# A change to a kernel

A Trainium2 kernel in raw Bass. Each change is traced through the code before it is run; then its result is given, and at the end why.

## The inputs

From the reference program:

~~~python
D_MODEL = 1024
BATCH = 1
SEQ = 512
DEPTH = 1
D_MIX = 2 * D_MODEL
SSD_INNER = D_MIX // 2
SSD_HEAD_DIM = 64
SSD_HEADS = SSD_INNER // SSD_HEAD_DIM
SSD_GROUPS = 2
SSD_HEADS_PER_GROUP = SSD_HEADS // SSD_GROUPS
SSD_STATE = 128
CONV_WIDTH = 4
CONV_DIM = SSD_INNER + 2 * SSD_GROUPS * SSD_STATE
CHUNK = 128
POOL_WINDOWS = (2, 4, 8, 16)
POOL_WIDTH = D_MIX - SSD_INNER
POOL_GROUP_DIM = POOL_WIDTH // len(POOL_WINDOWS)
IN_PROJ_DIM = SSD_INNER + CONV_DIM + SSD_HEADS + POOL_WIDTH
MEM_LEN = 256
XATTN_HEADS = 4
XATTN_HEAD_DIM = D_MODEL // XATTN_HEADS
D_FF = int(math.ceil((8 * D_MODEL / 3) / 256) * 256)
EPS = 1e-6
DEPTH_2 = 2
CHUNK_2 = 64
Q_BLOCK = 128
N_MIXERS = 2
HEAD_DIM = 128
N_MEM = 256
MEM_HEADS = 4
MEM_WIDTH = MEM_HEADS * HEAD_DIM
MIX_WIDTH = 2 * D_MODEL
CONV_WIDTH_2 = MIX_WIDTH - MEM_WIDTH
CONV_KERNEL = 31
ATT_HEADS = (MIX_WIDTH - MEM_WIDTH) // HEAD_DIM
ATT_WIDTH = ATT_HEADS * HEAD_DIM
IDX_HEADS = 8
IDX_DIM = 64
TOPK_MAX = 256
NEG = -1e30
def setup_inputs(seed=0):
    out = dict(first_inputs(seed))
    for name, value in second_inputs(seed + 1).items():
        if name != "x":
            out[name + "_2"] = value
    return out
def setup_inputs(seed=0):
    import zlib
    import numpy as np
    out = dict(_drawn_inputs(seed))
    spreads = {}
    factors = {'conv_b': 2.897,
     'd_skip': 5.67,
     'ssd_norm': 4.102,
     'pool_scale': 4.26,
     'xattn_norm': 8.0,
     'mem_norm': 8.0,
     'ffn_norm': 3.824,
     'mem_2': 3.003,
     'mem_ln_g_2': 8.0,
     'mem_ln_b_2': 8.0,
     'a_conv_b_2': 8.0,
     'a_ln_g_2': 5.576,
     'a_ln_b_2': 8.0,
     'a_w_mkv_2': 3.614,
     'a_post_b_2': 4.059,
     'b_w_mkv_2': 4.921,
     'b_post_b_2': 5.681}
    for name, (base, spread) in spreads.items():
        noise = np.random.default_rng([zlib.crc32(name.encode()), seed]).standard_normal(out[name].shape)
        drawn = base * np.exp(spread * noise) if base else spread * noise
        out[name] = __import__('jax').numpy.asarray(drawn.astype(out[name].dtype))
    for name, factor in factors.items():
        out[name] = (out[name] * factor).astype(out[name].dtype)
    return out
~~~

## The kernel

This version passes the check below. Parts that the changes do not touch are left out, as marked.

~~~python
from contextlib import ExitStack
import numpy as np
import concourse.bass as bass
from concourse import mybir
ALU = mybir.AluOpType
ACT = mybir.ActivationFunctionType
AX = mybir.AxisListType
F32 = mybir.dt.float32
F32R = mybir.dt.float32r
P = 128
D = 1024
DT = D // P
T = 512
# ... lines 14 to 16 left out
KT = 8
# ... lines 18 to 49 left out
    at, n = {}, 0
    for name, size in sizes:
        at[name] = n
# ... lines 53 to 76 left out
UNITS = [x for s in SLOT_UNITS for x in s]
# ... lines 78 to 86 left out
TASKS, N_TASKS = plan(
# ... lines 88 to 91 left out
    + [("mem2", 4), ("stat2", 1)]
    + [("s1_0", 2), ("s1_1", 2)] + [t for m in range(TT) for t in [(f"pT1_{m}", 2)] + ([(f"s1_{m + 2}", 2)] if m < TT - 2 else [])]
# ... lines 94 to 100 stand in the diff
        more = min((4 if j % 2 == 0 else 3) if j >= 4 else 0, len(CONV_POOL) * TAPS - n)
        plan_.append(range(n, n + more))
        n += more
    assert n == len(CONV_POOL) * TAPS
    return plan_
TAPS_AFTER = taps_after()
# ... lines 107 to 112 stand in the diff
    for i in range(N_TASKS):
        if i == TASKS["stat4"] + 1:
# ... lines 115 to 119 left out
        if i == CONV_FROM:
            CONV_BEFORE.extend(uses[2:])
# ... lines 122 to 130 stand in the diff
                    uses[q] += 1
        BANK.append(b)
# ... lines 133 to 135 left out
PARAM_SETS = [
# ... lines 137 to 139 left out
    [("mem_ln_g", "mem_ln_g_2", 8), ("mem_ln_b", "mem_ln_b_2", 8), ("a_conv_b", "a_conv_b_2", 12),
     ("a_ln_g", "a_ln_g_2", 12), ("a_ln_b", "a_ln_b_2", 12), ("a_post_g", "a_post_g_2", 8),
     ("a_post_b", "a_post_b_2", 8), ("b_post_g", "b_post_g_2", 8), ("b_post_b", "b_post_b_2", 8)],
] + [[(f"a_conv_w{i}", "a_conv_w_2", 124)] for i in range(3)]
SET_ROWS = [sum(r for _, _, r in s) for s in PARAM_SETS]
COL = {}
# ... lines 146 to 148 left out
        COL[_n] = _c
        _c += _r
N_COLS = _c
def program(nc, A, out):
    with ExitStack() as ctx:
        def sem(name):
            return ctx.enter_context(nc.semaphore(name))
        top = [nc.sbuf_base + 31 & ~31]
        ctx.enter_context(nc.sbuf_tensor("sbuf_map", [P, (nc.sbuf_usable_end - top[0]) // 4 - 16], F32))
        end = nc.sbuf_usable_end
        def at(name, shape, offset, dt=F32):
            return nc.alloc_sbuf_tensor_at(name, shape, dt, offset=offset)
# ... lines 161 to 165 left out
        KB = 1024
        hT = at("hT", [P, DT, T], region(16 * KB))
# ... lines 168 to 171 left out
        x_hi = at("x_hi", [P, DT, T], rX, F32R)
        x_lo = at("x_lo", [P, DT, T], region(16 * KB), F32R)
        rY = region(48 * KB)
# ... lines 175 to 179 left out
        rK = region(16 * KB)
# ... lines 181 to 187 left out
        ones = at("ones", [P, P], region(512))
        tri = at("tri", [P, P], region(512))
        cols = at("cols", [P, N_COLS], region(4 * N_COLS))
        eps = at("eps", [P, 2], region(8))
        bc = at("bc", [P, 3, HEADS], region(192))
        rSm = region(1856)
        rN = rS + 32 * KB
        rstd = at("rstd", [P, T], rN)
        mean = at("mean", [P, T], rN + 2 * KB)
# ... lines 197 to 284 left out
        isc = at("isc", [P, 9 * P], rY + 43 * KB)
        wi = at("wi", [P, TT, IH], rY + 43 * KB + 36 * P)
        m8 = at("m8", [P, 8], rY + 43 * KB + 36 * P + 128)
        dist = at("dist", [P, T], rN)
        rring = at("rring", [P, 2, T], rN + 2 * KB)
        pB2 = [at(f"pB2_{i}", [P, T], o) for i, o in enumerate((rN + 2 * KB, rN + 4 * KB, rN + 6 * KB, rY + 34 * KB))]
        pB = at("pB", [P, 4, T], rK)
        pTB = at("pTB", [P, TT, 4 * P], rY + 24 * KB)
        y0_hi = at("y0_hi", [P, 4, T], rY, F32R)
        y0_lo = at("y0_lo", [P, 4, T], rM, F32R)
        ym_hi = at("ym_hi", [P, MH_, T], rM + 8 * KB, F32R)
        ym_lo = at("ym_lo", [P, MH_, T], rK + 8 * KB, F32R)
# ... lines 297 to 302 stand in the diff
        def p_unit(u, i):
# ... lines 304 to 311 left out
        def a_parts(k):
            if k >= AH:
                return ya_hi[:, k - 8, :], ya_lo[:, k - AH, :]
            return (ya0_hi[:, k, :], ya_lo[:, 4 + k, :]) if k < 4 else (x_hi[:, k - 4, :], x_lo[:, k - 4, :])
# ... lines 316 to 322 left out
        t_bank = ctx.enter_context(nc.psum_tensor("t_bank", [P, 4, T], F32))
# ... lines 324 to 333 left out
        t_ready = sem("t_ready")
        t_free = [sem(f"t_free{i}") for i in range(4)]
        const_ready = sem("const_ready")
        dve_chain, act_chain, pool_chain = sem("dve_chain"), sem("act_chain"), sem("pool_chain")
        cols_ready = sem("cols_ready")
        mem1_sq, mem1_n, m1_hi, m1_lo = sem("mem1_sq"), sem("mem1_n"), sem("m1_hi"), sem("m1_lo")
        h_tile = sem("h_tile")
# ... lines 341 to 361 stand in the diff
        q_ready, mx_ready, e_ready, p_ready, pT_ready = sem("q_ready"), sem("mx_ready"), sem("e_ready"), sem("p_ready"), sem("pT_ready")
        o_hi, o_lo = sem("o_hi"), sem("o_lo")
        mem2_n, m2_hi, m2_lo, mvar = sem("mem2_n"), sem("m2_hi"), sem("m2_lo"), sem("mvar")
# ... lines 365 to 372 stand in the diff
        qm_ready, gate_ready = sem("qm_ready"), sem("gate_ready")
# ... lines 374 to 376 left out
        cn_ready, cs_ready, yf_ready, yf_hi, yf_lo = sem("cn_ready"), sem("cs_ready"), sem("yf_ready"), sem("yf_hi"), sem("yf_lo")
# ... lines 378 to 384 stand in the diff
        col = {n: (lambda c: (lambda k: cols[:, c + k:c + k + 1]))(c) for n, c in COL.items()}
        def w_cols(name, c0, k0=0):
            w = A[name][0]
            return lambda c: w[k0 * P:(k0 + KT) * P, bass.ds(c0 + c, WC)].rearrange("(k p) c -> p k c", p=P)
        def load_params(queue, s0, s1, done):
            for s in range(s0, s1):
                r = 0
                for name, arr, n in PARAM_SETS[s]:
                    if len(A[arr].shape) == 1:
                        v = A[arr].rearrange("(r c) -> r c", c=P)
                    elif len(A[arr].shape) == 2:
                        v = A[arr].rearrange("a (r c) -> (a r) c", c=P)
# ... lines 397 to 400 left out
                    queue.dma_start(p_rows[r:r + n, s, :], v).then_inc(done, 16)
# ... lines 402 to 404 left out
        def _(sp):
            def slot_free(j):
                sp.wait_ge(w_split, j - 1)
            def load(j, par, src, kt=KT, c=(0, WC)):
                h = kt // 2
                for a, b in ((0, h), (h, kt)):
                    sp.dma_start(w_raw[:, par, a:b, c[0]:c[1]], src[:, a:b, :]).then_inc(w_loaded[par], 16)
# ... lines 412 to 425 left out
            for m in range(TT):
                sp.dma_start(x_nat[:, m, :], A["x"][0][m * P:(m + 1) * P, :]).then_inc(in_x[m], 16)
# ... lines 428 to 435 left out
            sp.dma_start(mem1[:], A["mem"][0].rearrange("(m p) d -> p m d", p=P)).then_inc(in_mem1, 16)
            load_params(sp, 1, 5, in_small[1])
            for i, n in enumerate(("dt_bias", "a_log", "d_skip")):
                sp.dma_start(bc[:, i, :], A[n][0].partition_broadcast(P)).then_inc(in_bc, 16)
# ... lines 440 to 445 left out
            def broadcast_decays(c):
                src = acs_rows[c].rearrange("(k i) q -> k i q", i=2).partition_broadcast(P)
                dst = decays(c)
                for h in range(2):
                    sp.dma_start(dst[:, 4 * h:4 * h + 4], src[:, 4 * h:4 * h + 4]).then_inc(in_abc[c], 16)
            stream(JOBS["z"], 1, w_cols("w_in", Z0))
            sp.wait_ge(acs_moved, 1)
            sp.dma_start(acs_rows.rearrange("c h q -> h c q"), acsT[0:HEADS, :].rearrange("h (c q) -> h c q", c=CHUNKS)).then_inc(acs_out, 16)
            stream(JOBS["z"] + 1, 1, w_cols("w_in", Z0 + WC))
            sp.wait_ge(acs_out, 16)
# ... lines 456 to 461 left out
            sp.wait_ge(w_used, JOBS["z"] + 4)
            broadcast_decays(1)
            stream(JOBS["wo_pool"] + 1, 1, w_cols("w_out_mix", WC, 8))
            sp.wait_ge(t_ready, TASKS["ydiag0"] + 2)
            broadcast_decays(2)
            stream(JOBS["wo_pool"] + 2, 1, w_cols("w_out_mix", 2 * WC, 8))
            sp.wait_ge(y_ready, 2)
# ... lines 469 to 471 left out
            sp.wait_ge(y_ready, CHUNKS)
            sp.dma_start(mem2[:], A["mem_2"][0].rearrange("(m p) d -> p m d", p=P)).then_inc(in_mem2, 16)
# ... lines 474 to 478 left out
            sp.wait_ge(kv_ready, 1)
            sp.wait_ge(t_ready, TASKS[f"s1_{TT - 1}"] + 2)
            sp.dma_start(k_m[0][:], k_t[:]).then_inc(kv_moved, 16)
            sp.dma_start(v_m[0][:], v_t[:]).then_inc(kv_moved, 16)
            f0 = 0
            for c, n in enumerate(FF_CHUNKS):
                gu = A["w_gate_up"][0].rearrange("(k p) c -> p k c", p=P)
                base = JOBS[f"gu{c}"]
                with sp.Fori(0, n // 2) as t:
                    for i in range(2):
                        par = (base + i) % 2
                        slot_free(t * 2 + (base + i))
                        for h in range(2):
                            src = gu[:, :, bass.ds(t * (2 * P) + (h * D_FF + (f0 + i) * P), P)]
                            sp.dma_start(w_raw[:, par, :, h * P:(h + 1) * P], src).then_inc(w_loaded[par], 16)
# ... lines 494 to 504 left out
            with sp.Fori(0, GLU_1 // 2) as t:
                for i in range(2):
                    par = (base + i) % 2
                    slot_free(t * 2 + (base + i))
                    for h in range(2):
                        sp.dma_start(w_raw[:, par, :, h * P:(h + 1) * P], aw[:, :, bass.ds(t * (2 * P) + (h * CW + i * P), P)]).then_inc(w_loaded[par], 16)
            stream(JOBS["a_qm"], 2, w_cols("a_w_in_2", 2 * CW))
            for i in range(GLU_1, CT_):
                j = JOBS["a_glu2"] + i - GLU_1
                slot_free(j)
                for h in range(2):
                    c = h * CW + i * P
                    sp.dma_start(w_raw[:, j % 2, :, h * P:(h + 1) * P], aw[:, :, c:c + P]).then_inc(w_loaded[j % 2], 16)
# ... lines 518 to 520 left out
            def out_halves(base, w):
                for i in range(4):
                    j = base + i
                    slot_free(j)
                    for h, r0 in enumerate((AH, 0)):
                        src = w[r0 * P:(r0 + 4) * P, i * WC:(i + 1) * WC].rearrange("(k p) c -> p k c", p=P)
                        sp.dma_start(w_raw[:, j % 2, 4 * h:4 * h + 4, :], src).then_inc(w_loaded[j % 2], 16)
# ... lines 528 to 530 left out
            bw = A["b_w_in_2"][0].rearrange("(k p) c -> p k c", p=P)
            j = JOBS["b_k"]
            slot_free(j)
            for n, (c0, src, w) in enumerate(((0, int(o[1]), P), (P, int(o[4]), ID), (P + ID, int(o[4]), ID))):
                sp.dma_start(w_raw[:, j % 2, :, c0:c0 + w], bw[:, :, src:src + w]).then_inc(w_loaded[j % 2], 16)
            j = JOBS["b_v"]
            slot_free(j)
            for n, (c0, src, w) in enumerate(((0, int(o[2]), P), (P, int(o[5]), IH))):
                sp.dma_start(w_raw[:, j % 2, :, c0:c0 + w], bw[:, :, src:src + w]).then_inc(w_loaded[j % 2], 16)
            stream(JOBS["b_qi"], 2, w_cols("b_w_in_2", int(o[3])))
            stream(JOBS["b_qm"], 2, w_cols("b_w_in_2", int(o[6])))
            stream(JOBS["b_q"], 6, w_cols("b_w_in_2", 0))
            stream(JOBS["b_gate"], 2, w_cols("b_w_in_2", int(o[7]) + AH * P))
# ... lines 544 to 552 stand in the diff
        @block.gpsimd
        def _(pool):
            pool_n = [0]
            def link(ins):
                pool_n[0] += 1
                ins.then_inc(pool_chain, 1)
                pool.wait_ge(pool_chain, pool_n[0])
# ... lines 560 to 562 left out
            link(nc.gpsimd.memset(ones[:], 1.0))
            link(nc.gpsimd.affine_select(out=tri[:], in_=ones[:], compare_op=ALU.is_ge, fill=0.0, base=0,
# ... lines 565 to 571 left out
            nc.gpsimd.memset(eps[:, 1:2], LN_EPS).then_inc(const_ready, 1)
            def split(par):
                nc.gpsimd.tensor_scalar(w_hi[:, par], w_raw[:, par], 1.0, 0.0, ALU.mult, ALU.add).then_inc(pool_chain, 1)
# ... lines 575 to 585 left out
            def front_hi(dst, src):
                pool_n[0] += 1
                nc.gpsimd.tensor_scalar(dst, src, 1.0, 0.0, ALU.mult, ALU.add).then_inc(pool_chain, 1)
                pool.wait_ge(pool_chain, pool_n[0])
            for j, (kind, i) in enumerate(FRONT):
# ... lines 591 to 597 left out
                if j in KV_BY_ACT:
                    pool.wait_ge(kv_rounded, KV_BY_ACT.index(j) + 1)
# ... lines 600 to 623 left out
            def tap(n):
# ... lines 625 to 629 left out
                if k in (1, 3):
                    if k == 1 and n > TAPS:
                        pool.wait_ge(pconv_done, n // TAPS)
                    nc.gpsimd.tensor_tensor(acc_k[:], prod[(n - 1) % 4][:], p[:], ALU.add).then_inc(tap_chain, 2)
                    return
                pool.wait_ge(tap_chain, n - 1)
                nc.gpsimd.tensor_tensor(acc_k[:], acc_k[:], p[:], ALU.add).then_inc(tap_chain, 1)
                if k == TAPS - 1:
                    pool.wait_ge(tap_chain, n + 1)
                    nc.gpsimd.tensor_tensor(hc[:, tile, HP:HP + T], pacc[0][:], pacc[1][:], ALU.add).then_inc(pconv_done, 1)
# ... lines 640 to 650 left out
                    job(t * 2 + i, i, t * 32 + 32, t * 2 + (i - 1))
            pool.wait_ge(mm_o, TT)
# ... lines 653 to 659 stand in the diff
            job(odd + 1, 1, 32 * (odd // 2) + 32, odd)
            with pool.Fori(odd // 2 + 1, N_JOBS // 2) as t:
# ... lines 662 to 667 stand in the diff
                pe.wait_ge(w_split, j + 1)
                if free is not None:
                    pe.wait_ge(g_free[par], free)
            def products_T(par, hi, lo, kt=KT, n=T, k0=0, x0=0, pair=None, w=None, between=None):
                pair = par if pair is None else pair
                wh, wl = (w_hi[:, par], w_lo[:, par]) if w is None else w
                for f in range(2):
                    for k in range(kt):
                        ws = slice(f * P, (f + 1) * P)
                        for q, (ww, xx) in enumerate(((wh, hi), (wh, lo), (wl, hi))):
                            xk = xx(x0 + k) if callable(xx) else xx[:, x0 + k, 0:n]
                            last = nc.tensor.matmul(g_bank[:, 2 * pair + f, 0:n], ww[:, k0 + k, ws], xk,
                                                    start=(k == 0 and q == 0), stop=(k == kt - 1 and q == 2))
                        if between is not None:
                            between(f * kt + k)
                return last
# ... lines 684 to 703 left out
            def jobs(base, n, work):
                def one(j, par, free):
                    slot(j, par, free)
                    work(par).then_inc(w_used, 1)
                if base < 2 or n < 4:
                    for i in range(n):
                        j = base + i
                        one(j, j % 2, j // 2 if j >= 2 else None)
                    return
                with pe.Fori(0, n // 2) as t:
                    for i in range(2):
                        one(t * 2 + (base + i), (base + i) % 2, t + (base + i) // 2)
                for i in range(n // 2 * 2, n):
                    one(base + i, (base + i) % 2, (base + i) // 2)
            def bank(i):
                if BEFORE[i]:
                    pe.wait_ge(t_free[BANK[i]], BEFORE[i])
                return t_bank[:, BANK[i], :]
# ... lines 722 to 731 left out
            def squares_sum(i, nth):
                b = bank(i)
                pe.wait_ge(sq_used, nth * (DT - 1))
                nc.tensor.matmul(b, ones[:], sq_sum[:], start=True, stop=True).then_inc(t_ready, 1)
# ... lines 736 to 738 left out
            nc.tensor.transpose(bank(TASKS["params0"])[:, 0:n], p_rows[0:n, 0, :], ident[0:n, 0:n]).then_inc(t_ready, 1)
# ... lines 740 to 745 left out
            def params_1():
                pe.wait_ge(in_small[1], 16 * sum(len(s) for s in PARAM_SETS[1:]))
# ... lines 748 to 753 left out
                nc.tensor.transpose(bank(TASKS["params1"] + 1)[:, 0:n], p_rows[0:n, 4, :], ident[0:n, 0:n]).then_inc(t_ready, 1)
# ... lines 755 to 785 left out
            for j, (kind, i) in enumerate(FRONT):
# ... lines 787 to 791 left out
                if i == 0 and kind == "xbc":
                    for k in range(KT):
# ... lines 794 to 797 left out
                        pe.wait_ge(nlo_ready, k + 1)
# ... lines 799 to 808 left out
                if kind == "kv1k":
                    products_T(j % 2, m_hi, m_lo, n=MEM, w=wts).then_inc(w_used, 1)
                elif kind == "kv1v":
                    products_nat(j % 2, m_hi, m_lo, MT, w=wts).then_inc(w_used, 1)
                else:
                    if i == 1:
                        products_T(j % 2, x_hi, x_lo, w=wts, between=turns).then_inc(w_used, 1)
                    else:
                        products_T(j % 2, x_hi, x_lo, w=wts).then_inc(w_used, 1)
# ... lines 818 to 865 left out
            for c in range(CHUNKS):
# ... lines 867 to 872 left out
                if c:
                    pe.wait_ge(prev_ready, c)
# ... lines 875 to 894 left out
            products_as_ready(JOBS["wo_ssd"], x_hi, x_lo, lambda k: pe.wait_ge(ys_lo, 8 * (CHUNKS - 1) + k + 1))
# ... lines 896 to 904 left out
            products_as_ready(JOBS["q1"], y_hi, y_lo, lambda k: pe.wait_ge(nlo_ready, DT + k + 1))
# ... lines 906 to 908 left out
            pe.wait_ge(v1_ready, 4)
# ... lines 910 to 944 left out
            products_as_ready(JOBS["gu0"], x_hi, x_lo, lambda k: pe.wait_ge(nlo_ready, 2 * DT + k + 1))
# ... lines 946 to 957 left out
            products_as_ready(JOBS["a_glu"], x_hi, x_lo, lambda k: pe.wait_ge(nlo_ready, 3 * DT + k + 1))
# ... lines 959 to 1000 left out
            for n, k in enumerate(CONV_POOL + CONV_DVE):
                if n >= len(CONV_POOL):
                    pe.wait_ge(conv_done, n - len(CONV_POOL) + 1)
# ... lines 1004 to 1007 left out
            def out_first(base, parts, lo0):
# ... lines 1009 to 1011 left out
                for k in range(KT):
                    pe.wait_ge(yf_lo, lo0 + k + 1)
                    for f in range(2):
                        ws = slice(f * P, (f + 1) * P)
                        for q, (ww, xx) in enumerate(((w_hi, hi), (w_hi, lo), (w_lo, hi))):
# ... lines 1017 to 1019 left out
                jobs(base + 1, 3, lambda par: products_T(par, hi, lo))
            out_first(JOBS["a_out"], a_parts, 0)
            products_as_ready(JOBS["a_out"] + 4, x_hi, x_lo, lambda k: pe.wait_ge(yf_lo, 8 + k + 1))
            def last_output_jobs(base, name, layer):
                ln, h0 = TASKS[f"ln_{name}"], 48 + 16 * layer + 8
                jobs(base + 5, 1, lambda par: products_T(par, x_hi, x_lo))
                b = bank(ln)
                pe.wait_ge(h_done, h0 + 2)
# ... lines 1028 to 1044 stand in the diff
                last.then_inc(t_ready, 1)
                b = bank(ln + 3)
                pe.wait_ge(ln_var, layer + 1)
# ... lines 1048 to 1053 stand in the diff
                    last = nc.tensor.matmul(b[:, m * P:(m + 1) * P], ltok[:, 2, m:m + 1].to_broadcast([P, P]), ident[:], start=True, stop=True)
                last.then_inc(t_ready, 1)
            last_output_jobs(JOBS["a_out"], "a", 0)
            products_as_ready(JOBS["b_k"], x_hi, x_lo, lambda k: pe.wait_ge(nlo_ready, 4 * DT + k + 1))
            jobs(JOBS["b_v"], 1, lambda par: products_nat(par, x_hi, x_lo, TT, n=P + IH))
            def indexer(g):
                for i in range(4 * g, 4 * g + 4):
# ... lines 1061 to 1063 left out
                    b = bank(TASKS[f"idx{g}"] + i % 4)
# ... lines 1065 to 1074 left out
            def logits(u):
                qb, hg = UNITS[u]
                per = 4 // logit_banks(u)
                pe.wait_ge(b_in, 3 + 2 * (hg + 1))
# ... lines 1079 to 1086 left out
            def values(u):
                qb = UNITS[u][0]
                b = bank(TASKS[f"bV{u}"])
                pe.wait_ge(uT_ready, sum(UNITS[x][0] + 1 for x in range(u + 1)))
# ... lines 1091 to 1118 left out
            products_as_ready(JOBS["b_out"] + 4, x_hi, x_lo, lambda k: pe.wait_ge(yf_lo, 24 + k + 1))
# ... lines 1120 to 1126 stand in the diff
                last.then_inc(t_ready, 1)
        @block.scalar
        def _(act):
            def copy(o, i, scale=1.0):
                return nc.scalar.activation(o, i, ACT.Copy, scale=scale)
            def ready(i):
                act.wait_ge(t_ready, i + 1)
                return t_bank[:, BANK[i], :]
# ... lines 1135 to 1137 left out
            def link(ins):
                act_n[0] += 1
                ins.then_inc(act_chain, 1)
                act.wait_ge(act_chain, act_n[0])
# ... lines 1142 to 1154 left out
            nc.scalar.activation(mstat[:, 12:16], mstat[:, 8:12], ACT.Sqrt, bias=eps[:, 0:1], scale=1.0 / D).then_inc(x_std, 1)
# ... lines 1156 to 1162 left out
            for k in range(DT):
                b = ready(TASKS["xn"] + k)
                copy(x_hi[:, k, :], b, col["mix_norm"](k)).then_inc(nhi_ready, 1)
# ... lines 1166 to 1169 left out
            nc.scalar.activation(mstat[:, 2:4], mstat[:, 0:2], ACT.Sqrt, bias=eps[:, 0:1], scale=1.0 / D).then_inc(mem1_sq, 1)
            def params_and_memory():
# ... lines 1172 to 1182 left out
                for i in range(4):
                    b = ready(TASKS["mem1"] + i)
                    for kk in range(2):
                        k = 2 * i + kk
                        copy(m_hi[:, k, :], b[:, kk * MEM:(kk + 1) * MEM], col["mem_norm"](k)).then_inc(m1_hi, 1)
                for k in range(DT):
                    i = TASKS["x"] + k
                    b = ready(i)
                    copy(hT[:, k, :], b).then_inc(h_tile, 1)
                    act.wait_ge(h_tile, k + 1)
                    act.nop().then_inc(t_free[BANK[i]], 1)
            def kv_round(j):
                if j in KV_BY_ACT:
                    act.wait_ge(w_loaded[j % 2], 32 * (j // 2 + 1))
                    nc.scalar.activation(kv_hi[KV_AT.index(j) % 2][:], w_raw[:, j % 2], ACT.Copy).then_inc(kv_rounded, 1)
# ... lines 1198 to 1201 left out
            def v1_evac(i):
# ... lines 1203 to 1206 left out
                act.nop().then_inc(v1_ready, 1)
# ... lines 1208 to 1275 left out
            act.wait_ge(ac_ready, 1)
            nc.scalar.activation(eacs[:], acs[:], ACT.Exp)
            nc.scalar.activation(dtd[:], dtd[:], ACT.Exp)
            nc.scalar.activation(cdec[:], cdec[:], ACT.Exp).then_inc(ac_exp, 1)
# ... lines 1280 to 1363 left out
            def exps1(m):
# ... lines 1365 to 1367 left out
                for q in range(2):
                    i = TASKS[f"s1_{m}"] + q
                    b = ready(i)
                    for s in range(2):
                        h = 2 * q + s
                        last = nc.scalar.activation(pr[:, m % 2, h, :], b[:, s * MEM:(s + 1) * MEM], ACT.Exp,
                                                    bias=sst[:, m, 1, h:h + 1], scale=1.0 / 16, accum_out=sst[:, m, 2, h:h + 1])
# ... lines 1375 to 1411 left out
            for k in range(DT):
# ... lines 1413 to 1415 left out
                copy(x_hi[:, k, :], b).then_inc(nhi_ready, 1)
# ... lines 1417 to 1440 left out
            def glu_sigmoid(j, i):
                act.wait_ge(w_used, j + 1)
                nc.scalar.activation(nring[:, i % 2, :], g_bank[:, 2 * (j % 2) + 1, :], ACT.Sigmoid).then_inc(glu_s, 1)
# ... lines 1444 to 1474 left out
            def mem_late(layer, n):
                if n < 8 and n % 2 == 0:
# ... lines 1477 to 1480 left out
                    for q in range(2):
                        i = TASKS[f"ms{layer}_{m}"] + q
                        b = ready(i)
                        for s in range(2):
                            h = 2 * q + s
                            last = nc.scalar.activation(prm[:, h, :], b[:, s * MEM:(s + 1) * MEM], ACT.Exp,
                                                        bias=mst[:, 4 * layer + m, 1, h:h + 1], scale=float(P) ** -0.5,
# ... lines 1488 to 1525 left out
            for k in range(CT_):
# ... lines 1527 to 1529 left out
                nc.scalar.activation(sqa[k % len(sqa)], hc[:, k, HP:HP + T], ACT.Square).then_inc(csq_ready, 1)
# ... lines 1531 to 1540 left out
            for k in range(CT_):
# ... lines 1542 to 1544 left out
                nc.scalar.activation(hc[:, k, HP:HP + T], hc[:, k, HP:HP + T], ACT.Silu, bias=col["a_ln_b"](k),
                                     scale=col["a_ln_g"](k)).then_inc(cs_ready, 1)
# ... lines 1547 to 1550 left out
            def layer_norm(name, layer, last_norm):
                ln = TASKS[f"ln_{name}"]
                for k in range(DT):
# ... lines 1554 to 1573 stand in the diff
            copy(kB[:], g_bank[:, 2 * (j % 2), :])
            link(copy(kiT[:], g_bank[:, 2 * (j % 2) + 1, :]))
# ... lines 1576 to 1610 left out
            def values(u):
                qb, hg = UNITS[u]
# ... lines 1613 to 1661 left out
                    mem_late(1, n + 1)
            act.wait_ge(w_used, JOBS["b_gate"] + 8)
# ... lines 1664 to 1673 stand in the diff
        def _(dve):
            v = nc.vector
            chain = [0]
            def link(ins, behind=0):
                ins.then_inc(dve_chain, 1)
                chain[0] = chain[0] + 1
                dve.wait_ge(dve_chain, chain[0] - behind)
            def done(ins, *signals):
                link(ins)
                for s in signals:
                    dve.nop().then_inc(s, 1)
            def ready(i):
                dve.wait_ge(t_ready, i + 1)
                return t_bank[:, BANK[i], :]
# ... lines 1688 to 1723 left out
            for k in range(DT):
                r = TASKS["xn"] + k
                b = ready(r)
                dve.wait_ge(nhi_ready, k + 1)
# ... lines 1728 to 1811 left out
            dve.wait_ge(ac_exp, 1)
# ... lines 1813 to 1820 left out
            def chunk_inputs(c):
# ... lines 1822 to 1827 left out
                ins.then_inc(xdt_ready, 1)
# ... lines 1829 to 2009 left out
            def final_lo(k):
                dve.wait_ge(nhi_ready, 3 * DT + k + 1)
# ... lines 2012 to 2016 left out
            for k in range(DT):
                dve.wait_ge(t_free[N4_BANK[k]], N4_BEFORE[k])
                v.scalar_tensor_tensor(t_bank[:, N4_BANK[k], :], hT[:, k, :], col["final_norm"](k), r4, ALU.mult, ALU.mult).then_inc(nt_ready, 1)
# ... lines 2020 to 2024 left out
            def gated(tile, i):
                par = (JOBS["a_glu"] + i) % 2
                dve.wait_ge(glu_s, tile + 1)
# ... lines 2028 to 2058 left out
            def mem_max(layer, m):
# ... lines 2060 to 2063 left out
                v.tensor_scalar(mst[:, 4 * layer + m, 1, :], mst[:, 4 * layer + m, 0, :], -float(P) ** -0.5, None, ALU.mult).then_inc(mm_max, 1)
# ... lines 2065 to 2091 left out
            for k in range(CT_):
                c = hc[:, k, HP:HP + T]
                v.tensor_tensor(c, c, mean[:], ALU.subtract).then_inc(cent_ready, 1)
# ... lines 2095 to 2129 left out
            for k in range(CT_ + 2):
                if k < CT_:
                    c = hc[:, k, HP:HP + T]
                    v.tensor_tensor(c, c, rstd[:], ALU.mult).then_inc(cn_ready, 1)
# ... lines 2134 to 2143 left out
            def layer_norm(name, layer, gain, bias, last_norm):
                ln, base = TASKS[f"ln_{name}"], JOBS[f"{name}_out"]
                sums = [t_bank[:, q, :] for q, _ in LN_SUMS[f"ln_{name}"]]
                def centre(k0, k1):
                    for k in range(k0, k1):
                        v.scalar_tensor_tensor(hT[:, k, :], ready(ln), -1.0 / (2 * P), hT[:, k, :], ALU.mult, ALU.add).then_inc(ln_cent, 1)
                def add_up(k0, k1):
                    for k in range(k0, k1):
                        dve.wait_ge(ln_cent, DT * layer + k + 1)
                        dve.wait_ge(ln_sq, DT * layer + k + 1)
                        for q, new, first in ((0, hT[:, k, :], hT[:, 0, :]), (1, nring[:, k % 2, :], nring[:, 0, :])):
                            ins = v.tensor_tensor(ln_s[:, q, :] if k == 5 else sums[q], first if k == 1 else sums[q], new, ALU.add)
                            if k == 5:
                                done(ins, ln_sums, t_free[LN_SUMS[f"ln_{name}"][q][0]])
# ... lines 2158 to 2163 stand in the diff
                add_up(1, 4)
                add_out(base, 6, 7)
# ... lines 2166 to 2168 left out
                centre(6, 8)
# ... lines 2170 to 2178 stand in the diff
                        done(v.reciprocal(ltok[:, 2, :], ltok[:, 1, :]), ln_rtok)
                    link(v.scalar_tensor_tensor(hT[:, k, :], d, -1.0 / D, hT[:, k, :], ALU.mult, ALU.add))
                dve.wait_ge(ln_d, layer + 1)
                dve.nop().then_inc(t_free[BANK[ln + 1]], 1)
                def lo_part(k):
                    dve.wait_ge(nhi_ready, 4 * DT + k + 1)
                    v.scalar_tensor_tensor(x_lo[:, k, :], hT[:, k, :], bias(k), x_hi[:, k, :].bitcast(F32),
                                           ALU.add, ALU.subtract).then_inc(nlo_ready, 1)
                for k in range(DT):
# ... lines 2188 to 2203 stand in the diff
            link(v.tensor_scalar(dist[:], dist_i[:], 0.0, None, ALU.add))
# ... lines 2205 to 2208 left out
            def accumulate(g):
                for i in range(4 * g, 4 * g + 4):
# ... lines 2211 to 2214 left out
                    if h == 0:
                        ins = v.tensor_scalar(sc, r, wi[:, qb, h:h + 1], 0.0, ALU.mult, ALU.add)
# ... lines 2217 to 2232 left out
            def unit(u):
                qb, hg = UNITS[u]
# ... lines 2235 to 2298 left out
            for k in range(4, AH):
# ... lines 2300 to 2308 stand in the diff
          "a_ln_b_2", "a_w_mkv_2", "a_w_out_2", "a_post_g_2", "a_post_b_2", "b_w_in_2", "b_w_mkv_2", "b_w_out_2",
          "b_post_g_2", "b_post_b_2"]
def kernel(**inputs):
# ... lines 2312 to 2318 left out
    out = nc.dram_tensor("out", (1, T, D), F32, kind="ExternalOutput").ap()
# ... lines 2320 to 2322 left out
~~~

## The check

Each version is built for the chip and then run in the instruction-level simulator with its race detector on. The run must end, and the outputs must be finite and agree with the reference within bounds. A version can fail by a data race, a semaphore race, a deadlock, NaN or inf, wrong values, a read of memory that it has not written, or a refusal by the build. The simulator fills memory that was never written with NaN and refuses most reads of bytes that still belong to an earlier tile.

## Change 1, to the kernel above

~~~diff
--- before.py
+++ after.py
@@ -94,7 +94,7 @@
     + [("pv1", 8), ("stat3", 1), ("stat4", 1)]
     + [t for n in range(9) for t in mem_early_tasks(0, n) + mem_late_tasks(0, n)] + [("a_mean", 1), ("a_var", 1), ("ln_a", 5)]
     + [(f"idx{g}", 4) for g in range(5)] + mem_late_tasks(1, 0) + [t for n in range(N_SLOTS) for t in slot_tasks(n)]
-    + [("ln_b", 5), ("out", 8)])
+    + [("ln_b", 4), ("out", 8)])
 def taps_after():
     n, plan_ = 0, []
     for j in range(JOBS["a_out"] - JOBS["a_glu"]):
@@ -107,6 +107,8 @@
 CONV_FROM, CONV_TO = TASKS["ms0_0"], TASKS["a_mean"]
 BANK, BEFORE, CONV_BEFORE = [], [], []
 LN_SUMS = {}
+OUT_BY_ACT = [0, 2, 4]
+GAIN_DVE = 5
 N4_BANK, N4_BEFORE = [], []
 def plan_banks():
     uses = [0] * 4
@@ -122,9 +124,9 @@
             uses[2] += 1
             uses[3] += 1
         b = i % 2 if CONV_FROM <= i < CONV_TO + 2 else i % 4
-        for name in ("ln_a", "ln_b"):
-            if TASKS[name] <= i < TASKS[name] + 5:
-                b = (TASKS[name] + (0, 3, 0, 1, 2)[i - TASKS[name]]) % 4
+        for name, n in (("ln_a", 5), ("ln_b", 4)):
+            if TASKS[name] <= i < TASKS[name] + n:
+                b = (TASKS[name] + (0, 3, 1, 2, 0)[i - TASKS[name]]) % 4
             if i == TASKS[name]:
                 LN_SUMS[name] = [((b + 1 + q) % 4, uses[(b + 1 + q) % 4]) for q in range(2)]
                 for q, _ in LN_SUMS[name]:
@@ -297,6 +299,9 @@
         onat = at("onat", [P, 8, T], rS + 8 * KB)
         ln_s = at("ln_s", [P, 2, T], rS)
         ltok = at("ltok", [P, 3, TT], rSm + 1152)
+        gneg = at("gneg", [P, DT], rSm + 1216)
+        hg = at("hg", [P, GAIN_DVE, T], rY + 24 * KB)
+        b_row = at("b_row", [P, D], rK)
         dist_i = at("dist_i", [P, T], rK, mybir.dt.int32)
         ast = at("ast", [P, 13, 3, 4], rSm)
         mst = at("mst", [P, 8, 4, MH_], rSm + 640)
@@ -341,21 +346,20 @@
         sq_ready, sq_used = sem("sq_ready"), sem("sq_used")
         std_ready = sem("std_ready")
         nt_ready, nhi_ready, nlo_ready = sem("nt_ready"), sem("nhi_ready"), sem("nlo_ready")
-        k1_ready, v1_ready = sem("k1_ready"), sem("v1_ready")
+        v1_ready = sem("v1_ready")
         raw_ready = sem("raw_ready")
         conv_ready, silu_ready = sem("conv_ready"), sem("silu_ready")
         xs_ready = sem("xs_ready")
         dt_moved = sem("dt_moved")
         dtx, sp_e, sp_l, adt_ready = sem("dtx"), sem("sp_e"), sem("sp_l"), sem("adt_ready")
-        ac_ready, ac_exp, small_ready = sem("ac_ready"), sem("ac_exp"), sem("small_ready")
+        ac_ready, ac_exp = sem("ac_ready"), sem("ac_exp")
         d_hi, d_lo, d_ready, pool_group = sem("d_hi"), sem("d_lo"), sem("d_ready"), sem("pool_group")
         mvar_root, m2_t = sem("mvar_root"), sem("m2_t")
         yp_hi, yp_lo = sem("yp_hi"), sem("yp_lo")
         zs_ready = sem("zs_ready")
         acs_moved, acs_out, in_abc, relu_d = sem("acs_moved"), sem("acs_out"), [sem(f"in_abc{c}") for c in range(CHUNKS)], sem("relu_d")
         seg_ready, m_ready = sem("seg_ready"), sem("m_ready")
-        cb_ready = sem("cb_ready")
-        xdt_ready, prev_ready, prev_used = sem("xdt_ready"), sem("prev_ready"), sem("prev_used")
+        xdt_ready, prev_ready = sem("xdt_ready"), sem("prev_ready")
         y_ready, ysq_ready, yr_ready, yn_ready = sem("y_ready"), sem("ysq_ready"), sem("yr_ready"), sem("yn_ready")
         ys_hi, ys_lo = sem("ys_hi"), sem("ys_lo")
         h_done = sem("h_done")
@@ -365,8 +369,7 @@
         sg_ready, ga_ready, ff_hi, ff_lo = sem("sg_ready"), sem("ga_ready"), sem("ff_hi"), sem("ff_lo")
         kv_ready, kv_moved, gs_ready = sem("kv_ready"), sem("kv_moved"), sem("gs_ready")
         out_done = [sem("out_done0"), sem("out_done1")]
-        kb_used = sem("kb_used")
-        glu_s, conv_done, pads_a = sem("glu_s"), sem("conv_done"), sem("pads_a")
+        glu_s, conv_done = sem("glu_s"), sem("conv_done")
         glu_done, a_hi, tap_chain, pconv_done = sem("glu_done"), sem("a_hi"), sem("tap_chain"), sem("pconv_done")
         a_prod = sem("a_prod")
         out_hi = sem("out_hi")
@@ -378,7 +381,8 @@
         b_in, dist_ready, qi_ready = sem("b_in"), sem("dist_ready"), sem("qi_ready")
         relu_ready, acc_done = sem("relu_ready"), sem("acc_done")
         um_ready, ue_ready, up_ready, uT_ready, uo_ready = sem("um_ready"), sem("ue_ready"), sem("up_ready"), sem("uT_ready"), sem("uo_ready")
-        on_act, on_dve, fin_ready = sem("on_act"), sem("on_dve"), sem("fin_ready")
+        on_act, on_pool, on_dve, in_brow = sem("on_act"), sem("on_pool"), sem("on_dve"), sem("in_brow")
+        fin_dve, fin_act, hg_ready = sem("fin_dve"), sem("fin_act"), sem("hg_ready")
         ln_cent, ln_sq, ln_sq_used, ln_sums = sem("ln_cent"), sem("ln_sq"), sem("ln_sq_used"), sem("ln_sums")
         ln_dd = sem("ln_dd")
         ln_d, ln_pool, ln_var, ln_std, ln_rtok = sem("ln_d"), sem("ln_pool"), sem("ln_var"), sem("ln_std"), sem("ln_rtok")
@@ -544,9 +548,14 @@
             stream(JOBS["b_gate"] + 2, 6, w_cols("b_w_in_2", int(o[7])))
             out_halves(JOBS["b_out"], A["b_w_out_2"][0])
             stream(JOBS["b_out"] + 4, 4, w_cols("b_w_out_2", 0, 4))
+            sp.wait_ge(t_ready, TASKS["ln_b"])
+            sp.dma_start(b_row[:], A["b_post_b_2"][0].partition_broadcast(P)).then_inc(in_brow, 16)
             for i in range(8):
                 h, m = i // 4, i % 4
-                sp.wait_ge((on_act, on_dve)[i % 2], i // 2 + 1)
+                if i in OUT_BY_ACT:
+                    sp.wait_ge(on_pool, OUT_BY_ACT.index(i) + 1)
+                else:
+                    sp.wait_ge(on_dve, sum(q not in OUT_BY_ACT for q in range(i + 1)))
                 sp.dma_start(out[0, m * P:(m + 1) * P, h * T:(h + 1) * T], onat[:, i, :]).then_inc(out_done[i % 2], 16)
             for done_sem in out_done:
                 sp.wait_ge(done_sem, 16 * 4)
@@ -653,7 +662,7 @@
             nc.gpsimd.iota(dist_i[:], pattern=[[-1, T]], base=T - P, channel_multiplier=1).then_inc(dist_ready, 1)
             def less_rest_of_mean(layer):
                 pool.wait_ge(ln_d, layer + 1)
-                for k in range(4, DT):
+                for k in range((4, GAIN_DVE)[layer], DT):
                     nc.gpsimd.tensor_tensor(hT[:, k, :], hT[:, k, :], mean[:], ALU.subtract).then_inc(ln_pool, 1)
             job(odd, 0, 32 * (odd // 2) + 48, odd - 1)
             less_rest_of_mean(0)
@@ -662,6 +671,11 @@
                 for i in range(2):
                     job(t * 2 + i, i, t * 32 + (32 + 16 * (i == 0)), t * 2 + (i - 1))
             less_rest_of_mean(1)
+            pool.wait_ge(in_brow, 16)
+            for n, i in enumerate(OUT_BY_ACT):
+                h = i // 4
+                pool.wait_ge(on_act, n + 1)
+                nc.gpsimd.tensor_tensor(onat[:, i, :], onat[:, i, :], b_row[:, h * T:(h + 1) * T], ALU.add).then_inc(on_pool, 1)
         @block.tensor
         def _(pe):
             def slot(j, par, free):
@@ -1028,17 +1042,20 @@
                 for k in range(2):
                     last = nc.tensor.matmul(b, ones[:], hT[:, k, :], start=(k == 0), stop=(k == 1))
                 last.then_inc(t_ready, 1)
-                jobs(base + 6, 2, lambda par: products_T(par, x_hi, x_lo))
-                b = bank(ln + 1)
-                pe.wait_ge(ln_sums, 2 * layer + 1)
-                nc.tensor.matmul(b, ones[:], ln_s[:, 0, :], start=True, stop=False)
+                jobs(base + 6, 1, lambda par: products_T(par, x_hi, x_lo))
+                def first_sums(step):
+                    if step == 12:
+                        for q in range(2):
+                            b = bank(ln + 1 + q)
+                            pe.wait_ge(ln_sums, 2 * layer + 1 + q)
+                            nc.tensor.matmul(b, ones[:], ln_s[:, q, :], start=True, stop=False)
+                jobs(base + 7, 1, lambda par: products_T(par, x_hi, x_lo, between=first_sums))
+                b = t_bank[:, BANK[ln + 1], :]
                 for k in (6, 7):
                     pe.wait_ge(ln_cent, DT * layer + k + 1)
                     last = nc.tensor.matmul(b, ones[:], hT[:, k, :], start=False, stop=(k == 7))
                 last.then_inc(t_ready, 1)
-                b = bank(ln + 2)
-                pe.wait_ge(ln_sums, 2 * layer + 2)
-                nc.tensor.matmul(b, ones[:], ln_s[:, 1, :], start=True, stop=False)
+                b = t_bank[:, BANK[ln + 2], :]
                 for k in (6, 7):
                     pe.wait_ge(ln_sq, DT * layer + k + 1)
                     last = nc.tensor.matmul(b, ones[:], nring[:, k % 2, :], start=False, stop=(k == 7))
@@ -1048,6 +1065,8 @@
                 for m in range(TT):
                     last = nc.tensor.transpose(b[:, m * P:(m + 1) * P], rstd[:, m * P:(m + 1) * P], ident[:])
                 last.then_inc(t_ready, 1)
+                if layer == 1:
+                    return
                 b = bank(ln + 4)
                 pe.wait_ge(ln_rtok, layer + 1)
                 for m in range(TT):
@@ -1120,7 +1139,9 @@
             last_output_jobs(JOBS["b_out"], "b", 1)
             for i in range(8):
                 h, m = i // 4, i % 4
-                pe.wait_ge(fin_ready, 4 * h + 4)
+                pe.wait_ge(fin_dve, (4, GAIN_DVE)[h])
+                if h:
+                    pe.wait_ge(fin_act, DT - GAIN_DVE)
                 b = bank(TASKS["out"] + i)
                 for q in range(4):
                     last = nc.tensor.transpose(b[:, q * P:(q + 1) * P], hT[:, 4 * h + q, m * P:(m + 1) * P], ident[:])
@@ -1554,20 +1575,26 @@
                     act.wait_ge(ln_cent, DT * layer + k + 1)
                     if k >= 2:
                         act.wait_ge(ln_sq_used, 6 * layer + k - 1)
+                    if k == 6:
+                        link(nc.scalar.activation(ltok[:, 0, 0:1], eps[:, 1:2], ACT.Sqrt))
                     nc.scalar.activation(nring[:, k % 2, :], hT[:, k, :], ACT.Square).then_inc(ln_sq, 1)
+                    if last_norm and k < GAIN_DVE:
+                        copy(hg[:, k, :], hT[:, k, :], col["b_post_g"](k)).then_inc(hg_ready, 1)
                 copy(mean[:], ready(ln + 1), 1.0 / D).then_inc(ln_d, 1)
-                nc.scalar.activation(rstd[:], ready(ln + 1), ACT.Square).then_inc(ln_dd, 1)
-                link(nc.scalar.activation(ltok[:, 0, 0:1], eps[:, 1:2], ACT.Sqrt))
+                act.wait_ge(ln_d, layer + 1)
+                nc.scalar.activation(rstd[:], mean[:], ACT.Square, scale=float(D)).then_inc(ln_dd, 1)
                 b = ready(ln + 3).rearrange("p (m q) -> p m q", m=TT)[:, :, 0]
                 link(nc.scalar.activation(ltok[:, 1, :], b, ACT.Sqrt, bias=eps[:, 1:2], scale=1.0 / (D * D)))
                 act.nop().then_inc(t_free[BANK[ln + 3]], 1)
                 act.nop().then_inc(ln_std, 1)
+                if last_norm:
+                    for k in range(GAIN_DVE, DT):
+                        act.wait_ge(ln_pool, 4 + k - GAIN_DVE + 1)
+                        copy(hT[:, k, :], hT[:, k, :], col["b_post_g"](k)).then_inc(fin_act, 1)
+                    return
                 for k in range(DT):
                     act.wait_ge(nt_ready, (1 + layer) * DT + k + 1)
-                    if last_norm:
-                        nc.scalar.activation(hT[:, k, :], hT[:, k, :], ACT.Identity, bias=col["b_post_b"](k)).then_inc(fin_ready, 1)
-                    else:
-                        nc.scalar.activation(x_hi[:, k, :], hT[:, k, :], ACT.Identity, bias=col["a_post_b"](k)).then_inc(nhi_ready, 1)
+                    nc.scalar.activation(x_hi[:, k, :], hT[:, k, :], ACT.Identity, bias=col["a_post_b"](k)).then_inc(nhi_ready, 1)
             layer_norm("a", 0, False)
             j = JOBS["b_k"]
             act.wait_ge(w_used, j + 1)
@@ -1664,10 +1691,11 @@
             for k in range(4, AH):
                 y_hi_part(4 + k, k)
             layer_norm("b", 1, True)
-            for i in range(0, 8, 2):
+            act.wait_ge(ln_rtok, 2)
+            for i in OUT_BY_ACT:
                 r = TASKS["out"] + i
                 b = ready(r)
-                link(copy(onat[:, i, :], b))
+                link(copy(onat[:, i, :], b, ltok[:, 2, i % 4:i % 4 + 1]))
                 act.nop().then_inc(t_free[BANK[r]], 1)
                 act.nop().then_inc(on_act, 1)
         @block.vector
@@ -2158,6 +2186,8 @@
                             else:
                                 link(ins)
                         dve.nop().then_inc(ln_sq_used, 2 if k == 1 else 1)
+                if last_norm:
+                    link(v.tensor_scalar(gneg[:], cols[:, COL["b_post_g"]:COL["b_post_g"] + DT], -1.0 / D, None, ALU.mult))
                 for q, before in LN_SUMS[f"ln_{name}"]:
                     dve.wait_ge(t_free[q], before)
                 centre(0, 4)
@@ -2170,9 +2200,25 @@
                 dve.wait_ge(ln_cent, DT * (layer + 1))
                 dve.nop().then_inc(t_free[BANK[ln]], 1)
                 d = ready(ln + 1)
+                def less_d(k, d):
+                    dve.wait_ge(hg_ready, k + 1)
+                    done(v.scalar_tensor_tensor(hT[:, k, :], d, gneg[:, k:k + 1], hg[:, k, :], ALU.mult, ALU.add), fin_dve)
+                dve.wait_ge(ln_d, layer + 1)
+                if last_norm:
+                    less_d(0, d)
                 dve.wait_ge(ln_dd, layer + 1)
                 done(v.scalar_tensor_tensor(rstd[:], ready(ln + 2), float(D), rstd[:], ALU.mult, ALU.subtract),
                      t_free[BANK[ln + 2]], ln_var)
+                if last_norm:
+                    for k in range(GAIN_DVE):
+                        if k == 3:
+                            dve.wait_ge(ln_std, layer + 1)
+                            done(v.reciprocal(ltok[:, 2, :], ltok[:, 1, :]), ln_rtok)
+                        if k >= 1:
+                            less_d(k, d)
+                    dve.wait_ge(ln_d, layer + 1)
+                    dve.nop().then_inc(t_free[BANK[ln + 1]], 1)
+                    return
                 for k in range(4):
                     if k == 2:
                         dve.wait_ge(ln_std, layer + 1)
@@ -2188,16 +2234,15 @@
                     if k >= 4:
                         dve.wait_ge(ln_pool, 4 * layer + k - 3)
                     v.scalar_tensor_tensor(hT[:, k, :], hT[:, k, :], gain(k), ready(ln + 4), ALU.mult, ALU.mult).then_inc(nt_ready, 1)
-                    if k and not last_norm:
+                    if k:
                         lo_part(k - 1)
                 dve.wait_ge(nt_ready, (1 + layer) * DT + DT)
                 dve.nop().then_inc(t_free[BANK[ln + 4]], 1)
-                if not last_norm:
-                    lo_part(DT - 1)
-                    dve.wait_ge(nlo_ready, 5 * DT)
-                    for k in range(DT):
-                        ins = v.tensor_scalar(hT[:, k, :], hT[:, k, :], bias(k), None, ALU.add)
-                    link(ins)
+                lo_part(DT - 1)
+                dve.wait_ge(nlo_ready, 5 * DT)
+                for k in range(DT):
+                    ins = v.tensor_scalar(hT[:, k, :], hT[:, k, :], bias(k), None, ALU.add)
+                link(ins)
             add_out(JOBS["a_out"], 1, 6)
             layer_norm("a", 0, col["a_post_g"], col["a_post_b"], False)
             dve.wait_ge(dist_ready, 1)
@@ -2300,9 +2345,12 @@
                 y_rest(4 + k, k)
             add_out(JOBS["b_out"], 0, 6)
             layer_norm("b", 1, col["b_post_g"], col["b_post_b"], True)
-            for i in range(1, 8, 2):
-                r = TASKS["out"] + i
-                done(v.tensor_copy(onat[:, i, :], ready(r)), t_free[BANK[r]], on_dve)
+            dve.wait_ge(in_brow, 16)
+            for i in range(8):
+                if i not in OUT_BY_ACT:
+                    r = TASKS["out"] + i
+                    done(v.scalar_tensor_tensor(onat[:, i, :], ready(r), ltok[:, 2, i % 4:i % 4 + 1],
+                                                b_row[:, i // 4 * T:(i // 4 + 1) * T], ALU.mult, ALU.add), t_free[BANK[r]], on_dve)
 _NAMES = ["x", "mem", "mix_norm", "w_in", "conv_w", "conv_b", "dt_bias", "a_log", "d_skip", "ssd_norm", "pool_w",
           "pool_scale", "w_out_mix", "xattn_norm", "mem_norm", "w_q", "w_kv", "w_o", "ffn_norm", "w_gate_up", "w_down",
           "final_norm", "mem_2", "mem_ln_g_2", "mem_ln_b_2", "a_w_in_2", "a_conv_w_2", "a_conv_b_2", "a_ln_g_2",
~~~

### Trace

1. Hunks in order.
- Plan: `("ln_b", 4)` drops one PSUM task; `out` starts one index earlier.
- New `OUT_BY_ACT = [0, 2, 4]` and `GAIN_DVE = 5`.
- `plan_banks`: bank offsets become (0,3,1,2,0), with four tasks for ln_b.
- SBUF: `gneg` at rSm+1216, `hg` at rY+24K, `b_row` at rK.
- Semaphores: several deleted; `on_pool`, `in_brow`, `fin_dve`, `fin_act`, `hg_ready` added.
- SP: a DMA fills `b_row`; output waits move to `on_pool` and `on_dve`.
- Pool: layer 1 subtracts the mean from tiles 5..7 only, then adds bias to onat 0, 2, 4.
- PE: `first_sums` opens two groups inside job base+7; layer 1 returns after ln+3; out waits change.
- Act: early Sqrt, `hg` copies, rstd taken from `mean`, gain on tiles 5..7, scaled output copies.
- DVE: `gneg`, `less_d`, early return, output by `scalar_tensor_tensor`.

2. Banks. Let L be the residue of `TASKS["ln_x"]` mod 4. ln is in L, ln+1 in L+3, ln+2 in L+1, ln+3 in L+2, ln+4 in L. The DVE sums occupy L+1 and L+2. Does ln+2 overwrite a live sum? At k=5 the q=0 sum goes to `ln_s`, then `done(ins, ln_sums, t_free[...])` frees L+1. `uses[q] += 1` counts that use, and `bank(ln + 2)` waits for it. ln+3 needs L+2, freed by the q=1 `done`. ln+4 needs L, freed by `dve.nop().then_inc(t_free[BANK[ln]], 1)`. All are ordered.

3. Next users. For ln_b, out 0 has index ln+4, bank L; out 1 follows ln+2 in L+1; out 2 follows ln+3 in L+2; out 3 follows ln+1 in L+3. Their frees are DVE after `ln_cent`, DVE with `ln_var`, Act `t_free[BANK[ln + 3]]`, and DVE just before its return. Each bank has exactly one free per use. For ln_a, idx0 begins at ln+5 in L+1, and ln+4 in L is freed after `nt_ready`. Counts agree.

4. Can PE wait inside job base+7 for something that needs that job? Step 12 is f=1, k=4. It waits `ln_sums` 2·layer+1 and +2. These come from `add_up` at k=5, needing `ln_cent` and `ln_sq` for k=5. Tiles 4 and 5 come from `add_out(base, 6, 7)`, whose job precedes base+7. Tiles 6 and 7 alone need job 7, and `centre(6, 8)` is printed after the omitted lines 2166 to 2168. Whether the k=4..5 sums precede `add_out` for job 7 lies in those omitted lines. The printed sequence, add_up(1,4), then job 6, then a gap, then centre(6,8), is consistent with it; no printed line makes a cycle. Act squares k=4,5 wait `ln_sq_used` 6·layer+3 and +4, given by sums of k=2 and 3, so Act does not close one either.

5. Accumulation. Does opening L+3 and L+1 disturb the g_bank product? The Trainium skill (PSUM) says that `first_mm` clears bits only in the bank written, over the quadrants written. g_bank and t_bank are separate tensors. The two new groups sit in different banks, and each later continues with `start=False`, stopping at k=7. DVE at that time reads bank L in `centre(6, 8)`, and L+2's sum is already copied out. There is no common bank.

6. Act and DVE on ln+1. Act copies bank L+3 to `mean` and signals `ln_d`. rstd is now `Square(mean, scale=D)`, after `act.wait_ge(ln_d, layer + 1)`, which closes the same-engine read-after-write. DVE waits `ln_d` before `less_d(0, d)`, so it does not read L+3 beside Act's copy. Value: (D·sum/D)² = sum², and D·sumsq − sum² is D²·var, as `scale=1.0 / (D * D)` expects.

7. `hg` and `less_d`. Act writes hg 0..4 after `ln_cent`, hence after `ready(ln)` and every earlier PE read of pTB at rY+24K (8 KiB). hg is 5·2 KiB, ending at rY+34K, exactly where `pB2_3` begins. Other tenants of 32K..34K are in omitted lines. DVE waits `hg_ready` k+1 before overwriting hT[k]; the Act copy follows the Square of that tile, so both reads are covered. PE read hT 0 and 1 for ln, which `ready(ln)` covers. Result: g·c − g·sum/D, correct. `gneg` is linked before use; ltok ends at rSm+1200, below 1216, and gneg ends at 1248 of 1856.
Does the global name `hg` clash with `qb, hg = UNITS[u]`? The printed assignments are inside `unit`, `values` and `logits`, so they are local there; `layer_norm` sees the tensor.

8. Tiles 5..7. Layer 0 gives `ln_pool` 4; layer 1 gives 5, 6, 7. Act waits 4+k−5+1: 5, 6, 7. Its in-place gain follows Pool's write. Pool starts after `ln_d` 2, which follows PE's sum over tiles 6 and 7 and, through PE's `ln_sums` wait, DVE's read of tile 5. PE's ln+2 group also waited for `ln_sq` on 7, but the mean copy waits only ln+1; are Act's squares finished? The squares precede the mean copy on Act's queue, which the Trainium skill calls strict FIFO, and `link` on Sqrt waits at k=6. Squares 6 and 7 still lie between that link and the mean copy. They read hT[6] and hT[7], and Pool's writes to tiles 6 and 7 are the second and third subtractions, after the completed mean copy on the same FIFO datapath. Layer 0 has the same dependence with its four tiles, so the change gives it no new form.

9. Output waits. i=0..3: `fin_dve` 4, tiles 0..3. i=4..7: `fin_dve` 5 and `fin_act` 3, covering tiles 4..7. DVE at k=3 waits `ln_std`, which needs ln+3, which needs `ln_var`, already signalled. `ln_rtok` reaches 2 in layer 1; Act waits 2 before reading `ltok[:, 2, i % 4]`. DVE linked its own reciprocal. Transposed rows are tokens m=i%4, so rstd[token] is the right per-partition scalar, and bias columns h·512 match.

10. `b_row`. [P,1024] is 4 KiB at rK, within pB's 8 KiB; ym_lo starts at rK+8K. SP waits `t_ready` ≥ `TASKS["ln_b"]`, so every PE transpose before ln_b is done, pB's consumers among them. dist_i was read at layer B's start, far earlier. Readers DVE and Pool both wait `in_brow` 16. `A["b_post_b_2"][0]` needs a leading axis, as the neighbouring `A["b_w_in_2"][0]` has; `load_params` accepts two dimensions and 8 rows means 1024 elements, which fits (1,1024).

11. Engines. Pool adds SBUF to SBUF. DVE has one PSUM tensor input, one SBUF tensor and a pointer scalar, legal by the PSUM page. Pool waits `on_act` n+1, raised after the linked copy. SP: i=0,2,4 wait `on_pool` 1,2,3; i=1,3,5,6,7 wait `on_dve` 1..5. Each `out_done` gets four DMAs, matching 16·4. Out 4 needs bank L freed by Act's out 0, and out 6 needs L+2 freed by Act's out 2; neither depends on a later instruction of the waiting engine.

12. Deleted semaphores do not occur on printed remaining lines; `fin_ready` users are all replaced.

13. No fault was found. The riskiest points are the mid-job `ln_sums` wait, closed by job 6 supplying tiles 4 and 5 as far as the printed lines show, and the reuse of rK and rY+24K, closed by `sp.wait_ge(t_ready, TASKS["ln_b"])` and `act.wait_ge(ln_cent, ...)`. The forecast is a pass.

Verdict before the run: it passes the check (chance of passing: 81 in 100).

### Result

The version passed the check. It also gave the right result on a Trainium2 chip.

## Why change 1 passed

A near version failed with a data race:

~~~text
PsumBankConflict: PSUM bank conflict (core 0): DVE READ(t_bank) and the earlier Activation READ(t_bank) both use PSUM bank 5, partitions 0-31, and nothing orders them: the earlier instruction is Activation instruction #792 and engine DVE is only synchronized with Activation instructions through #787.
Prior Instruction I-11214 : ACT Activation wait:S[t_ready]>=248 out=[dt.float32@rstd_73_set:[[512, 128], [1, 512]]] in=[dt.float32@t_bank_set+512:[[2048, 128], [1, 512]], 0, 1, 0] func=ActivationFunctionType.Square  update:S[ln_dd]++1
[cut]
~~~

From that version to this one:

~~~diff
--- before.py
+++ after.py
@@ -1582,5 +1582,6 @@
                         copy(hg[:, k, :], hT[:, k, :], col["b_post_g"](k)).then_inc(hg_ready, 1)
                 copy(mean[:], ready(ln + 1), 1.0 / D).then_inc(ln_d, 1)
-                nc.scalar.activation(rstd[:], ready(ln + 1), ACT.Square).then_inc(ln_dd, 1)
+                act.wait_ge(ln_d, layer + 1)
+                nc.scalar.activation(rstd[:], mean[:], ACT.Square, scale=float(D)).then_inc(ln_dd, 1)
                 b = ready(ln + 3).rearrange("p (m q) -> p m q", m=TT)[:, :, 0]
                 link(nc.scalar.activation(ltok[:, 1, :], b, ACT.Sqrt, bias=eps[:, 1:2], scale=1.0 / (D * D)))
@@ -2203,4 +2204,5 @@
                     dve.wait_ge(hg_ready, k + 1)
                     done(v.scalar_tensor_tensor(hT[:, k, :], d, gneg[:, k:k + 1], hg[:, k, :], ALU.mult, ALU.add), fin_dve)
+                dve.wait_ge(ln_d, layer + 1)
                 if last_norm:
                     less_d(0, d)
~~~

The weak place is PSUM bank `BANK[ln + 1]`. Act reads it for `mean`, and `less_d(0, d)` now reads it on DVE before the wait on `ln_dd`.

In the near version Act read it twice, in the copy and in the `Square`. The message names the second: Activation #792, `Square` from `t_bank` into `rstd`, against a DVE read in bank 5, partitions 0-31. DVE was synchronized with Activation only through #787. The DVE instruction is likely `less_d(0, d)`, since no wait on `ln_d` or `ln_dd` stood before it.

Two changes, three added lines in the diff, remove this. `nc.scalar.activation(rstd[:], mean[:], ACT.Square, scale=float(D))` takes its input from SBUF, after `act.wait_ge(ln_d, layer + 1)`, so the copy is Act's only read of that bank. `dve.wait_ge(ln_d, layer + 1)` then holds DVE until that copy has completed. The wait alone would leave the old `Square` unordered (not run).

The rule comes from the message and from the Trainium skill's PSUM page: two engines may not use one bank and quadrant at once, reads against reads included. In the kernel before the change, `dve.wait_ge(ln_dd, layer + 1)` preceded DVE's first printed use of `d` and followed Act's last read of the bank.

The trace in hindsight. The forecast was right. Step 6 decided it: it found the copy to be ordered before `less_d(0, d)` by `ln_d`, and `rstd` to be taken from `mean`. Recounted: `hg` takes 5 times 2 KiB and ends at rY+34K, `ln_pool` is awaited at 5, 6 and 7, and `on_dve` reaches 5. Step 13 ranked the mid-job `ln_sums` wait and the reuse of rK as riskiest, while the near run broke at step 6's bank. Steps 4 and 7 rested in part on left-out lines: the order of the k=4 and 5 sums, and other tenants of 32K to 34K. The passing run shows no deadlock and no reported race there.

To carry over. When a read of a PSUM bank is moved ahead of a wait, list every other engine's access to that bank and quadrant, reads included, and check that a wait before the moved read covers the last of them.
